# Expert down projection rewritten as three float32r products of high and low parts, with the split buffers overlaid on idle SBUF and the final load and store moved to the sync queue

A Trainium2 kernel in raw Bass, reviewed for correctness before it was run.

## The reference

~~~python
import jax, jax.numpy as jnp
from jax import lax
import numpy as np
D_MODEL = 1024
BATCH = 1
SEQ = 512
DEPTH = 1
CHUNK = 64
MEM_LEN = 256
MIX_DIM = D_MODEL
GLA_HEADS = 4
GLA_DV = MIX_DIM // 2 // GLA_HEADS
GLA_DK = GLA_DV // 2
GLA_GATE_RANK = 16
GLA_TAU = 16.0
SB_HEADS = 8
SB_HD = MIX_DIM // 2 // SB_HEADS
SB_BLOCK = 128
MEM_HEADS = 4
MEM_HD = D_MODEL // MEM_HEADS
N_EXPERTS = 32
TOP_K = 4
D_EXPERT = D_MODEL
SWIGLU_LIMIT = 7.0
SWIGLU_ALPHA = 1.702
EXPERT_BLOCK = 128
EPS = 1e-5
Q_G = GLA_HEADS * GLA_DK
V_G = GLA_HEADS * GLA_DV
SB_W = SB_HEADS * SB_HD
IN_SPLITS = (Q_G, Q_G, V_G, GLA_GATE_RANK, V_G, SB_W, SB_W, SB_W)
IN_DIM = sum(IN_SPLITS)
IN_OFFSETS = tuple(int(v) for v in np.cumsum(IN_SPLITS)[:-1])
kernel_name = "hybrid_gla_stickbreak_moe_block"
def rmsnorm(x, g):
    xf = x.astype(jnp.float32)
    y = xf * lax.rsqrt(jnp.mean(xf * xf, axis=-1, keepdims=True) + EPS)
    return (y * g.astype(jnp.float32)).astype(x.dtype)
def gla_group(q, k, v, log_a):
    B, S, H, dk = q.shape
    dv = v.shape[-1]
    nc = S // CHUNK
    qc = q.reshape(B, nc, CHUNK, H, dk)
    kc = k.astype(jnp.float32).reshape(B, nc, CHUNK, H, dk)
    vc = v.astype(jnp.float32).reshape(B, nc, CHUNK, H, dv)
    G = jnp.cumsum(log_a.astype(jnp.float32).reshape(B, nc, CHUNK, H, dk), axis=2)
    G_end = G[:, :, -1]
    k_dec = kc * jnp.exp(G_end[:, :, None] - G)
    U = jnp.einsum('bnshd,bnshv->bnhdv', k_dec, vc)
    decay = jnp.exp(G_end)
    def step(state, inp):
        d, u = inp
        state = d[..., None] * state + u
        return state, state
    init = jnp.zeros((B, H, dk, dv), jnp.float32)
    _, states = lax.scan(step, init, (jnp.moveaxis(decay, 1, 0), jnp.moveaxis(U, 1, 0)))
    states = jnp.moveaxis(states, 0, 1)
    o = jnp.einsum('bnthd,bnhdv->bnthv', qc.astype(jnp.float32), states)
    return o.reshape(B, S, H, dv).astype(q.dtype)
def stick_breaking_group(q, k, v):
    B, S, H, d = q.shape
    scale = d ** -0.5
    outs = []
    for i in range(S // SB_BLOCK):
        t0 = i * SB_BLOCK
        L = t0 + SB_BLOCK
        qb = q[:, t0:L]
        kb = k[:, :L]
        vb = v[:, :L].astype(jnp.float32)
        z = jnp.einsum('bthd,bshd->bhts', qb, kb).astype(jnp.float32) * scale
        t_pos = t0 + jnp.arange(SB_BLOCK)
        s_pos = jnp.arange(L)
        mask = s_pos[None, :] < t_pos[:, None]
        log_1mb = jnp.where(mask, jax.nn.log_sigmoid(-z), 0.0)
        suffix = lax.cumsum(log_1mb, axis=3, reverse=True) - log_1mb
        A = jnp.where(mask, jnp.exp(jax.nn.log_sigmoid(z) + suffix), 0.0)
        outs.append(jnp.einsum('bhts,bshd->bthd', A, vb))
    return jnp.concatenate(outs, axis=1).astype(q.dtype)
def memory_cross_attention(hq, m, w_mq, w_mk, w_mv, w_mo):
    B, S, _ = hq.shape
    M = m.shape[1]
    q = (hq @ w_mq).reshape(B, S, MEM_HEADS, MEM_HD)
    k = (m @ w_mk).reshape(B, M, MEM_HEADS, MEM_HD)
    v = (m @ w_mv).reshape(B, M, MEM_HEADS, MEM_HD)
    s = jnp.einsum('bthd,bmhd->bhtm', q, k).astype(jnp.float32) * (MEM_HD ** -0.5)
    p = jax.nn.softmax(s, axis=-1).astype(v.dtype)
    o = jnp.einsum('bhtm,bmhd->bthd', p, v).reshape(B, S, MEM_HEADS * MEM_HD)
    return o @ w_mo
def moe_ffn(h, w_router, b_router, w_gu, b_gu, w_down, b_down):
    B, S, D = h.shape
    N = B * S
    hf = h.reshape(N, D)
    logits = (hf @ w_router + b_router).astype(jnp.float32)
    top_vals, top_idx = lax.top_k(logits, TOP_K)
    gates = jax.nn.softmax(top_vals, axis=-1).astype(h.dtype)
    NK = N * TOP_K
    flat_e = top_idx.reshape(NK).astype(jnp.int32)
    flat_w = gates.reshape(NK)
    flat_tok = jnp.repeat(jnp.arange(N, dtype=jnp.int32), TOP_K)
    order = jnp.argsort(flat_e)
    sorted_e = flat_e[order]
    counts = jnp.bincount(flat_e, length=N_EXPERTS).astype(jnp.int32)
    padded = ((counts + EXPERT_BLOCK - 1) // EXPERT_BLOCK) * EXPERT_BLOCK
    pad_end = jnp.cumsum(padded)
    pad_start = pad_end - padded
    start = jnp.cumsum(counts) - counts
    rank = jnp.arange(NK, dtype=jnp.int32) - start[sorted_e]
    dest = pad_start[sorted_e] + rank
    n_blocks = -(-(NK + N_EXPERTS * (EXPERT_BLOCK - 1)) // EXPERT_BLOCK)
    M = n_blocks * EXPERT_BLOCK
    slot_tok = jnp.full((M,), N, jnp.int32).at[dest].set(flat_tok[order])
    slot_w = jnp.zeros((M,), h.dtype).at[dest].set(flat_w[order])
    block_start = jnp.arange(n_blocks, dtype=jnp.int32) * EXPERT_BLOCK
    block_expert = jnp.minimum(jnp.sum(block_start[:, None] >= pad_end[None, :], axis=1), N_EXPERTS - 1).astype(jnp.int32)
    h_pad = jnp.concatenate([hf, jnp.zeros((1, D), hf.dtype)], axis=0)
    xs = h_pad[slot_tok].reshape(n_blocks, EXPERT_BLOCK, D)
    def expert_block(args):
        xb, e = args
        gu = xb @ w_gu[e] + b_gu[e]
        gate, lin = gu[:, :D_EXPERT], gu[:, D_EXPERT:]
        gate = jnp.minimum(gate, SWIGLU_LIMIT)
        lin = jnp.clip(lin, -SWIGLU_LIMIT, SWIGLU_LIMIT)
        act = (lin + 1.0) * (gate * jax.nn.sigmoid(SWIGLU_ALPHA * gate))
        return act @ w_down[e] + b_down[e]
    ys = lax.map(expert_block, (xs, block_expert)).reshape(M, D) * slot_w[:, None]
    out = jax.ops.segment_sum(ys, slot_tok, num_segments=N + 1)[:N]
    return out.reshape(B, S, D)
def setup_inputs(seed: int = 0) -> dict:
    key = jax.random.key(seed)
    ks = jax.random.split(key, 24)
    def nrm(k, shape, scale):
        return jax.random.normal(k, shape, jnp.float32) * scale
    def gain(k, shape):
        return 1.0 + 0.05 * jax.random.normal(k, shape, jnp.float32)
    L = DEPTH
    return {
        'x': nrm(ks[0], (BATCH, SEQ, D_MODEL), 1.0),
        'mem': nrm(ks[1], (BATCH, MEM_LEN, D_MODEL), 1.0),
        'g_mix': gain(ks[2], (L, D_MODEL)),
        'w_in': nrm(ks[3], (L, D_MODEL, IN_DIM), D_MODEL ** -0.5),
        'w_gla_gate': nrm(ks[4], (L, GLA_GATE_RANK, Q_G), GLA_GATE_RANK ** -0.5),
        'b_gla_gate': nrm(ks[5], (L, Q_G), 0.5),
        'g_gla_head': gain(ks[6], (L, GLA_DV)),
        'w_out': nrm(ks[7], (L, MIX_DIM, D_MODEL), MIX_DIM ** -0.5),
        'g_mem_q': gain(ks[8], (L, D_MODEL)),
        'g_mem_kv': gain(ks[9], (L, D_MODEL)),
        'w_mq': nrm(ks[10], (L, D_MODEL, MEM_HEADS * MEM_HD), D_MODEL ** -0.5),
        'w_mk': nrm(ks[11], (L, D_MODEL, MEM_HEADS * MEM_HD), D_MODEL ** -0.5),
        'w_mv': nrm(ks[12], (L, D_MODEL, MEM_HEADS * MEM_HD), D_MODEL ** -0.5),
        'w_mo': nrm(ks[13], (L, MEM_HEADS * MEM_HD, D_MODEL), (MEM_HEADS * MEM_HD) ** -0.5),
        'g_ffn': gain(ks[14], (L, D_MODEL)),
        'w_router': nrm(ks[15], (L, D_MODEL, N_EXPERTS), D_MODEL ** -0.5),
        'b_router': nrm(ks[16], (L, N_EXPERTS), 0.01),
        'w_gu': nrm(ks[17], (L, N_EXPERTS, D_MODEL, 2 * D_EXPERT), D_MODEL ** -0.5),
        'b_gu': nrm(ks[18], (L, N_EXPERTS, 2 * D_EXPERT), 0.02),
        'w_down': nrm(ks[19], (L, N_EXPERTS, D_EXPERT, D_MODEL), D_EXPERT ** -0.5),
        'b_down': nrm(ks[20], (L, N_EXPERTS, D_MODEL), 0.02),
        'g_final': gain(ks[21], (D_MODEL,)),
    }
def reference(x, mem, g_mix, w_in, w_gla_gate, b_gla_gate, g_gla_head, w_out,
              g_mem_q, g_mem_kv, w_mq, w_mk, w_mv, w_mo,
              g_ffn, w_router, b_router, w_gu, b_gu, w_down, b_down, g_final):
    B, S, _ = x.shape
    for l in range(DEPTH):
        h = rmsnorm(x, g_mix[l])
        proj = h @ w_in[l]
        qg, kg, vg, glr, rg, qs, ks_, vs = jnp.split(proj, IN_OFFSETS, axis=-1)
        log_a = jax.nn.log_sigmoid((glr @ w_gla_gate[l] + b_gla_gate[l]).astype(jnp.float32)) / GLA_TAU
        o_gla = gla_group(qg.reshape(B, S, GLA_HEADS, GLA_DK) * (GLA_DK ** -0.5),
                          kg.reshape(B, S, GLA_HEADS, GLA_DK),
                          vg.reshape(B, S, GLA_HEADS, GLA_DV),
                          log_a.reshape(B, S, GLA_HEADS, GLA_DK))
        o_gla = rmsnorm(o_gla, g_gla_head[l]).reshape(B, S, V_G) * jax.nn.silu(rg)
        o_sb = stick_breaking_group(qs.reshape(B, S, SB_HEADS, SB_HD),
                                    ks_.reshape(B, S, SB_HEADS, SB_HD),
                                    vs.reshape(B, S, SB_HEADS, SB_HD)).reshape(B, S, SB_W)
        x = x + jnp.concatenate([o_gla, o_sb], axis=-1) @ w_out[l]
        x = x + memory_cross_attention(rmsnorm(x, g_mem_q[l]), rmsnorm(mem, g_mem_kv[l]),
                                       w_mq[l], w_mk[l], w_mv[l], w_mo[l])
        x = x + moe_ffn(rmsnorm(x, g_ffn[l]), w_router[l], b_router[l],
                        w_gu[l], b_gu[l], w_down[l], b_down[l])
    return rmsnorm(x, g_final)
_drawn_inputs = setup_inputs
def setup_inputs(seed=0):
    import zlib
    import numpy as np
    out = dict(_drawn_inputs(seed))
    spreads = {}
    factors = {'b_gu': 5.846, 'b_down': 6.682}
    for name, (base, spread) in spreads.items():
        noise = np.random.default_rng([zlib.crc32(name.encode()), seed]).standard_normal(out[name].shape)
        drawn = base * np.exp(spread * noise) if base else spread * noise
        out[name] = __import__('jax').numpy.asarray(drawn.astype(out[name].dtype))
    for name, factor in factors.items():
        out[name] = (out[name] * factor).astype(out[name].dtype)
    return out
~~~

## The kernel before

This version passed the check below.

Parts that the change does not touch are left out, as marked.

~~~python
from contextlib import ExitStack
import numpy as np
import concourse.bass as bass
from concourse import mybir
F32 = mybir.dt.float32
I32 = mybir.dt.int32
U32 = mybir.dt.uint32
ALU = mybir.AluOpType
ACT = mybir.ActivationFunctionType
AX = mybir.AxisListType
P = 128
T = 512
TT = T // P
D = 1024
KT = D // P
M = 256
MT_ = M // P
EPS = 1e-5
GLA_CHUNK = 64
N_CHUNKS = T // GLA_CHUNK
TAU = 16.0
SB_HEADS = 8
MEM_HEADS = 4
E = 32
K = 4
C = 96
OVER = T // C
MAX_ITEMS = E + T * K // C
COLS = MAX_ITEMS + 1
PADS = C
LIMIT = 7.0
ALPHA = 1.702
QG, KG, VG, GLR, RG, QS, KS, VS = 0, 256, 512, 1024, 1040, 1552, 2064, 2576
# ... lines 34 to 49 left out
FILL = [
# ... lines 51 to 59 left out
DVE_FILL = {"kg", "gz", "U", "rg", "O"}
def plan_banks():
# ... lines 62 to 100 left out
    for h in range(MEM_HEADS):
        for dt in range(2):
            plan.add(("oc", h, dt), "act" if dt else "dve")
    for i in range(TT):
        for half in range(2):
# ... lines 106 to 116 left out
SB_SEG = [(0, 0, 0), (1, 0, 512), (2, 0, 896), (2, 256, 1152)]
SB_COLS = 1280
def build(nc, x, mem, g_mix, w_in, w_gla_gate, b_gla_gate, g_gla_head, w_out, g_mem_q, g_mem_kv,
          w_mq, w_mk, w_mv, w_mo, g_ffn, w_router, b_router, w_gu, b_gu, w_down, b_down, g_final, out):
    plan = plan_banks()
    rows_dram = nc.dram_tensor("rows_scratch", [T, D], F32).ap()
    acc_dram = nc.dram_tensor("acc_scratch", [T + PADS, D], F32).ap()
    table_dram = nc.dram_tensor("table_scratch", [C * COLS, 2], F32).ap()
    with ExitStack() as ctx:
        def sb(name, shape, dt=F32):
            return ctx.enter_context(nc.sbuf_tensor(name, shape, dt))
        def sem(name):
            return ctx.enter_context(nc.semaphore(name))
        ring = sb("ring", [P, 6, 4096])
        scratch = ring[:, 4:6, :].rearrange("p a b -> p (a b)")
        X = sb("X", [P, TT, D])
        A = sb("A", [P, 4096])
        H = sb("H", [P, KT, T])
        MIX = sb("MIX", [P, KT, T])
        VSb = sb("VSb", [P, 2048])
        VGb = sb("VGb", [P, 2048])
        RGb = sb("RGb", [P, 2048])
        STb = sb("STb", [P, 2048])
        QGb = sb("QGb", [P, 1024])
        KDb = sb("KDb", [P, 1024])
        ident = sb("ident", [P, P])
        neg_tri = sb("neg_tri", [P, P])
        neg_ones = sb("neg_ones", [P, P])
        chunk_after = sb("chunk_after", [P, P])
        before = sb("before", [P, P])
        ones = sb("ones", [P, P])
        chunk_of = sb("chunk_of", [P, 2])
        one_col = sb("one_col", [P, 1])
        eps_col = sb("eps_col", [P, 1])
        bguT = sb("bguT", [P, 16, E])
        gcols = sb("gcols", [P, 4 * KT + 1])
        w_glr = sb("w_glr", [P, KT, 16])
        w_gate = sb("w_gate", [17, 256])
        ssq = sb("ssq", [P, 32])
        rstd = sb("rstd", [P, 32])
        decay = sb("decay", [P, 16])
        xn = A[:, :].rearrange("p (i d) -> p i d", i=TT)
        gain_rows = RGb[0:33, 0:P]
        bgu_rows = MIX[0:E, 0:4, :].rearrange("p a b -> p (a b)")
# ... lines 161 to 222 left out
        table = KDb[0:C, 0:2 * COLS].rearrange("p (n two) -> p n two", two=2)
        acc_row = KDb[0:C, 108:108 + COLS].bitcast(I32)
        src_row = KDb[0:C, 164:164 + COLS].bitcast(I32)
        item_expert = KDb[:, 220:220 + 64].bitcast(I32)
        n_items_i = KDb[:, 284:285].bitcast(I32)
        gather_idx = KDb[0:C, 286:287].bitcast(I32)
        scatter_idx = KDb[0:C, 287:288].bitcast(I32)
        gate_cur = KDb[0:C, 288:289]
        bias_cur = KDb[:, 296:312]
        src_f = KDb[0:C, 320:320 + COLS]
        x_rows = H[0:C, 0:2, :].rearrange("p a b -> p (a b)")
        y_rows = H[0:C, 2:4, :].rearrange("p a b -> p (a b)")
        g_fin = H[:, 4:6, :].rearrange("p a b -> p (a b)")
        fl = MIX[:, :, :].rearrange("p a b -> p (a b)")
        xsT = fl[:, 0:768].rearrange("p (k c) -> p k c", k=KT)
        actT = fl[:, 768:1536].rearrange("p (k c) -> p k c", k=KT)
        gate_h = fl[:, 1536:1920].rearrange("p (k c) -> p k c", k=4)
        lin_h = fl[:, 1920:2304].rearrange("p (k c) -> p k c", k=4)
        sig_h = fl[:, 2304:2688].rearrange("p (k c) -> p k c", k=4)
        psum = ctx.enter_context(nc.psum_tensor("psum", [P, 8, 512], F32))
        def bank(name):
            return psum[:, plan.bank[name], :]
        s_const = sem("constants_built")
        s_x = [sem(f"x_tile_loaded_{i}") for i in range(TT)]
        s_gain = sem("gain_rows_loaded")
        s_bgu = sem("b_gu_rows_loaded")
        s_small = sem("gla_small_loaded")
        s_mem = sem("mem_rows_loaded")
        s_route_w = sem("router_weights_loaded")
        s_bd = sem("b_down_loaded")
        s_gfin = sem("g_final_loaded")
        s_w = [sem(f"ring_slot_loaded_{s}") for s in range(6)]
        s_full = sem("psum_bank_filled")
        s_act_took = sem("bank_emptied_by_act")
        s_dve_took = sem("bank_emptied_by_dve")
# ... lines 258 to 279 left out
        s_prob = sem("probs_normalized")
        s_rowsout = sem("rows_stored")
        s_accinit = sem("accumulator_stored")
        s_x2b = sem("residual_with_bias_ready")
        s_negv = sem("top_value_negated")
        s_gexp = sem("gate_exp_ready")
        s_picks = sem("picks_ready")
        s_pay = sem("payload_ready")
        s_pref = sem("table_prefilled")
        s_tab = sem("table_scattered")
        s_tabl = sem("table_loaded")
        s_items = sem("items_ready")
        s_gidx = sem("gather_index_ready")
        s_xrow = sem("item_rows_gathered")
        s_xt = sem("item_rows_transposed")
        s_xs = sem("item_xT_ready")
        s_gu = sem("item_gu_bank_filled")
        s_gut = sem("item_gu_half_taken")
        s_gmin = sem("item_gate_clamped")
        s_sig = sem("item_exp_ready")
        s_actT = sem("item_act_half_ready")
        s_d0 = sem("item_down_first_half_used")
        s_y = sem("item_y_filled")
        s_gcur = sem("item_gate_column_ready")
        s_yrow = sem("item_y_rows_ready")
        s_sidx = sem("scatter_index_ready")
        s_scat = sem("item_rows_added")
        s_mstep = sem("item_dve_step")
        s_final = sem("final_tile_loaded")
        s_fss = sem("final_square_sum_ready")
        s_fout = sem("final_rows_ready")
        s_out = sem("output_stored")
        class Chain:
            def __init__(self, engine, semaphore):
                self.engine, self.sem, self.n = engine, semaphore, 0
            def inc(self, ins):
                self.n += 1
                ins.then_inc(self.sem, 1)
            def wait(self):
                self.engine.wait_ge(self.sem, self.n)
            def link(self, ins):
                self.inc(ins)
                self.wait()
        def wait_filled(eng, name):
# ... lines 324 to 330 left out
        LOADS = [
# ... lines 332 to 340 left out
        LOADED = [sum(s == l[0] for l in LOADS) for s in range(6)]
        SLOT_FREED = {0: ("qm", 3), 1: ("qm", 7), 2: ("y2", 3, 0), 3: ("y2", 3, 1),
                      4: ("oc", 3, 1), 5: ("oc", 3, 1)}
        def wait_slot(eng, s, nth):
            eng.wait_ge(s_w[s], 16 * nth)
        ITEM = [(0, "gate0"), (1, "lin0"), (4, "gate1"), (5, "lin1"), (2, "down0"), (3, "down1")]
        def chunk_source(e, what):
# ... lines 348 to 356 left out
            return w_down[0, e, h:h + 512, :].rearrange("(k p) c -> p k c", p=P)
        def chunk_place(s, what):
            if what.startswith("down"):
                return ring[:, s, :].rearrange("p (k c) -> p k c", k=4)
            return slot(s)
        block = ctx.enter_context(nc.Block())
        @block.sync
        def _(sp):
            for i in range(TT):
                sp.dma_start(X[:, i, :], x[0, i * P:(i + 1) * P, :]).then_inc(s_x[i], 16)
            for s, src, after in LOADS:
                if after is not None:
                    wait_filled(sp, after)
                sp.dma_start(slot(s), src).then_inc(s_w[s], 16)
            for s, what in ITEM:
                wait_filled(sp, SLOT_FREED[s])
                sp.dma_start(chunk_place(s, what), chunk_source(0, what)).then_inc(s_w[s], 16)
            sp.wait_ge(s_items, 1)
            n = sp.value_load(n_items_i[0:1, 0:1], min_val=E, max_val=MAX_ITEMS)
            with sp.Fori(1, n) as t:
                e = sp.value_load(item_expert[0:1, bass.ds(t, 1)], min_val=0, max_val=E - 1)
                for j, (s, what) in enumerate(ITEM):
                    if j < 4:
                        sp.wait_ge(s_gu, 4 * t - 3 + j)
                    elif j == 4:
                        sp.wait_ge(s_d0, t)
                    else:
                        sp.wait_ge(s_y, t)
                    sp.dma_start(chunk_place(s, what), chunk_source(e, what)).then_inc(s_w[s], 16)
        @block.tensor
        def _(pe):
            mm = nc.tensor.matmul
            def begin(name):
                b = plan.before[name]
                if b is not None:
                    wait_emptied(pe, b)
                return bank(name)
            def done(last):
                last.then_inc(s_full, 1)
            def contract(dst, lhs, rhs):
                for k in range(KT):
                    last = mm(dst, lhsT=lhs(k), rhs=rhs(k), start=k == 0, stop=k == KT - 1)
                return last
            pe.wait_ge(s_const, 1)
            pe.wait_ge(s_gain, 80)
            b = begin(("gcols",))
            done(nc.tensor.transpose(b[:, 0:33], gain_rows, ident[0:33, 0:33]))
            def transpose_rows(stage, src, count):
                for k in range(KT):
# ... lines 406 to 411 left out
                    done(last)
            transpose_rows("hT", xn, 0)
            for k in range(KT):
                wait_emptied(pe, ("hT", k))
# ... lines 416 to 433 left out
            def fill(g):
                kind = g[0]
                b = begin(g)
                if kind == "qg":
                    j = g[1]
                    wait_slot(pe, 3, 1)
                    done(contract(b, lambda k: slot(3)[:, k, j * P:(j + 1) * P], lambda k: H[:, k, :]))
                elif kind == "kg":
                    i = g[1]
                    pe.wait_ge(s_small, 48)
                    contract(b[:, 0:16], lambda k: H[:, k, i * P:(i + 1) * P], lambda k: w_glr[:, k, :])
                    done(contract(b[:, 16:272], lambda k: H[:, k, i * P:(i + 1) * P],
                                  lambda k: slot(3)[:, k, 256:512]))
                elif kind == "vg":
                    i = g[1]
                    wait_slot(pe, 0, 2)
# ... lines 450 to 624 left out
            for h in range(MEM_HEADS):
                for mt in range(MT_):
                    wait_emptied(pe, ("pT", h, mt))
                for dt in range(2):
                    b = begin(("oc", h, dt))
                    for mt in range(MT_):
                        o = h * 256 + dt * P
                        last = mm(b, lhsT=vm[:, mt, o:o + P], rhs=probsT[:, h, mt, :],
                                  start=mt == 0, stop=mt == 1)
                    done(last)
            for dt in range(2):
                wait_emptied(pe, ("oc", 3, dt))
            project_out("y2", 4, tuple(range(KT)))
            transpose_rows("h3T", xn, 2 * TT)
            for k in (6, 7):
                wait_emptied(pe, ("h3T", k))
# ... lines 641 to 651 left out
            for i in range(TT):
                for i2 in range(i + 1):
                    mm(b[:, i * E:(i + 1) * E], lhsT=(before if i2 == i else ones)[:, :],
                       rhs=picks[:, i2, :], start=i2 == 0, stop=i2 == i)
            for i in range(TT):
                last = mm(b[:, TT * E:(TT + 1) * E], lhsT=ones[:, :], rhs=picks[:, i, :], start=i == 0,
                          stop=i == TT - 1)
            done(last)
# ... lines 660 to 663 left out
            for i in range(TT):
                for half in range(2):
                    b = begin(("bd", i, half))
                    done(mm(b, lhsT=gate_eT[i * E:(i + 1) * E, :],
                            rhs=bdown[i * E:(i + 1) * E, half * 512:(half + 1) * 512],
                            start=True, stop=True))
            wait_emptied(pe, ("bd", 3, 1))
            def item_transpose(t):
                pe.wait_ge(s_xrow, 16 * (t + 1))
                for k in range(KT):
                    last = nc.tensor.transpose(psum[:, 4 + k // 4, (k % 4) * C:(k % 4 + 1) * C],
                                               x_rows[:, k * P:(k + 1) * P], ident[0:C, 0:C])
                last.then_inc(s_xt, 1)
            def item_up(t):
                first = isinstance(t, int)
                pe.wait_ge(s_xs, t + 1)
                for j, (s, _) in enumerate(ITEM[:4]):
                    pe.wait_ge(s_w[s], 16 * (LOADED[s] + 1 + t))
                    if not first:
                        pe.wait_ge(s_gut, 2 * t - 1 + j // 2)
                    for f in range(4):
                        for k in range(KT):
                            last = mm(psum[:, j, f * C:(f + 1) * C], lhsT=slot(s)[:, k, f * P:(f + 1) * P],
                                      rhs=xsT[:, k, :], start=k == 0, stop=k == KT - 1)
                    last.then_inc(s_gu, 1)
            def item_down(t, first=False):
                if not first:
                    pe.wait_ge(s_yrow, t)
                for fk in range(KT):
                    s = ITEM[4 + fk // 4][0]
                    if fk % 4 == 0:
                        pe.wait_ge(s_actT, 2 * t + 1 + fk // 4)
                        pe.wait_ge(s_w[s], 16 * (LOADED[s] + 1 + t))
                    for half in range(2):
                        last = mm(psum[0:C, 6 + half, :], lhsT=actT[:, fk, :],
                                  rhs=chunk_place(s, "down")[:, fk % 4, half * 512:(half + 1) * 512],
                                  start=fk == 0, stop=fk == KT - 1)
                    if fk == 3:
                        last.then_inc(s_d0, 1)
                last.then_inc(s_y, 1)
            pe.wait_ge(s_items, 1)
            n = pe.value_load(n_items_i[0:1, 0:1], min_val=E, max_val=MAX_ITEMS)
            item_transpose(0)
            item_up(0)
            item_transpose(1)
            item_down(0, first=True)
            with pe.Fori(1, n) as t:
                item_up(t)
                item_transpose(t + 1)
                item_down(t)
        @block.scalar
        def _(act):
            ch = Chain(act, s_act)
            go = nc.scalar.activation
            nc.scalar.preload_act_table_set("natural_log_exp_and_others")
            for n, g in enumerate((g_mix, g_mem_q, g_mem_kv, g_ffn)):
                act.dma_start(gain_rows[n * KT:(n + 1) * KT, :],
                              g[0, :].rearrange("(k p) -> k p", p=P)).then_inc(s_gain, 16)
# ... lines 722 to 735 left out
            def norm_rows(base, col):
                for i in range(TT):
                    base(i)
                    ch.link(go(xn[:, i, :], X[:, i, :], ACT.Square, accum_out=ssq[:, col + i:col + i + 1]))
                    ch.link(power_half(rstd[:, col + i:col + i + 1], ssq[:, col + i:col + i + 1], D))
                    go(xn[:, i, :], X[:, i, :], ACT.Copy,
                       scale=rstd[:, col + i:col + i + 1]).then_inc(s_xn, 1)
            act.wait_ge(s_const, 1)
            def x_loaded(i):
                act.wait_ge(s_x[i], 16)
            norm_rows(x_loaded, 0)
            def scaled_by_gain(name, dst, gain, k):
                wait_filled(act, name)
                took(name, go(dst, bank(name), ACT.Copy, scale=gcols[:, gain * KT + k:gain * KT + k + 1]))
            wait_emptied(act, ("gcols",))
            for k in range(1, KT, 2):
                scaled_by_gain(("hT", k), H[:, k, :], 0, k)
            for j in (1, 3):
                wait_filled(act, ("qs", j))
                took(("qs", j), go(qsT[:, j, :], bank(("qs", j)), ACT.Copy, scale=0.125))
            for j in (1, 3):
                wait_filled(act, ("ks", j))
                took(("ks", j), go(ksT[:, j, :], bank(("ks", j)), ACT.Copy))
            wait_filled(act, ("bgu",))
            took(("bgu",), go(bguT[:, :, :].rearrange("p f e -> p (f e)"), bank(("bgu",)), ACT.Copy))
            for i in (1, 3):
                wait_filled(act, ("vs", i))
# ... lines 763 to 854 left out
            for c in (1, 3):
                wait_filled(act, ("km", c))
                took(("km", c), go(kmT[:, 2 * c:2 * c + 2, :].rearrange("p a b -> p (a b)"),
                                   bank(("km", c)), ACT.Copy))
            for mi in range(MT_):
                wait_filled(act, ("vm", mi, 1))
                took(("vm", mi, 1), go(vm[:, mi, 512:1024], bank(("vm", mi, 1)), ACT.Copy))
            wait_filled(act, ("mT", 3))
            for q in range(TT):
# ... lines 864 to 867 left out
            for j in (1, 3, 5, 7):
                wait_filled(act, ("qm", j))
                took(("qm", j), go(qmT[:, j, :], bank(("qm", j)), ACT.Copy, scale=1.0 / 16.0))
            for i in range(TT):
                for hp in range(2):
# ... lines 873 to 882 left out
            for h in range(MEM_HEADS):
                wait_filled(act, ("pT", h, 1))
                took(("pT", h, 1), go(probsT[:, h, 1, :], bank(("pT", h, 1)), ACT.Copy))
            for h in range(MEM_HEADS):
                wait_filled(act, ("oc", h, 1))
                took(("oc", h, 1), go(MIX[:, 2 * h + 1, :], bank(("oc", h, 1)), ACT.Copy))
            def res2(i):
                act.wait_ge(s_res, TT + i + 1)
            wait_filled(act, ("y2", 0, 0))
            norm_rows(res2, 8)
            for i in range(TT):
                act.wait_ge(s_xn, 2 * TT + i + 1)
                act.dma_start(rows_dram[i * P:(i + 1) * P, :], xn[:, i, :]).then_inc(s_rowsout, 16)
            for k in range(1, KT, 2):
                scaled_by_gain(("h3T", k), H[:, k, :], 3, k)
            act.wait_ge(s_negv, 1)
            for i in range(TT):
                ins = go(gate4[:, i, :], top_v[:, i, 0:K], ACT.Exp, bias=neg_v0[:, i:i + 1],
                         accum_out=gsum[:, i:i + 1])
                if i < TT - 1:
                    ch.inc(ins)
            ins.then_inc(s_gexp, 1)
            for i in range(TT):
                act.wait_ge(s_x2b, i + 1)
                act.dma_start(acc_dram[i * P:(i + 1) * P, :], X[:, i, :]).then_inc(s_accinit, 16)
            act.dma_start(g_fin, g_final.rearrange("(a d) -> a d", a=1).broadcast_to([P, D]))\
                .then_inc(s_gfin, 16)
            def item(t):
                first = isinstance(t, int)
                for half in range(2):
                    act.wait_ge(s_gmin, 2 * t + 1 + half)
                    if not (first and half == 0):
                        act.wait_ge(s_actT, 2 * t + half)
                    go(sig_h, gate_h, ACT.Exp, scale=-ALPHA).then_inc(s_sig, 1)
                if not first:
                    act.wait_ge(s_yrow, t)
                go(gate_cur, table[:, bass.ds(t, 1), 1], ACT.Copy).then_inc(s_gcur, 1)
                act.wait_ge(s_gcur, t + 1)
                act.wait_ge(s_y, t + 1)
                if not first:
                    act.wait_ge(s_scat, 16 * t)
                go(y_rows.rearrange("p (a b) -> p a b", a=2), psum[0:C, 6:8, :], ACT.Copy,
                   scale=gate_cur).then_inc(s_yrow, 1)
            act.wait_ge(s_items, 1)
            n = act.value_load(n_items_i[0:1, 0:1], min_val=E, max_val=MAX_ITEMS)
            item(0)
            with act.Fori(1, n) as t:
                item(t)
            act.wait_ge(s_scat, 16 * n)
            for i in range(TT):
                act.dma_start(X[:, i, :], acc_dram[i * P:(i + 1) * P, :]).then_inc(s_final, 16)
                act.wait_ge(s_final, 16 * (i + 1))
            for i in range(TT):
                ch.link(go(xn[:, i, :], X[:, i, :], ACT.Square, accum_out=ssq[:, i:i + 1]))
                power_half(rstd[:, i:i + 1], ssq[:, i:i + 1], D).then_inc(s_fss, 1)
            for i in range(TT):
                act.wait_ge(s_fout, i + 1)
                act.dma_start(out[0, i * P:(i + 1) * P, :], xn[:, i, :]).then_inc(s_out, 16)
            act.wait_ge(s_out, 16 * TT)
        @block.vector
        def _(dve):
            ch = Chain(dve, s_dve)
            v = nc.vector
            n_took = [0]
            def took(name, ins):
                assert plan.taker[name] == "dve"
                n_took[0] += 1
                assert plan.emptied(name) == n_took[0], name
                ins.then_inc(s_dve_took, 1)
            def copy_out(name, dst, scale=None):
                wait_filled(dve, name)
                if scale is None:
                    took(name, v.tensor_copy(dst, bank(name)))
                else:
                    took(name, v.tensor_scalar(dst, bank(name), scale, None, ALU.mult))
            wait_filled(dve, ("gcols",))
            took(("gcols",), v.tensor_copy(gcols[:, :], bank(("gcols",))[:, 0:33]))
# ... lines 960 to 968 left out
            def sb_softplus(h):
                dve.wait_ge(s_sbln, h + 1)
                b0 = 3 * (h % 2)
                w, s_ = sb_w[h % 2], sb_sp[h % 2]
                ch.inc(v.scalar_tensor_tensor(s_[:, 0:512], psum[:, b0, :], 0.0, w[:, 0:512],
                                              ALU.max, ALU.add))
                v.scalar_tensor_tensor(s_[:, 512:SB_COLS].rearrange("p (a b) -> p a b", a=2),
                                       psum[:, b0 + 1:b0 + 3, 0:384], 0.0,
                                       w[:, 512:SB_COLS].rearrange("p (a b) -> p a b", a=2),
                                       ALU.max, ALU.add).then_inc(s_sbsp, 1)
            def gla_gate(tp):
# ... lines 980 to 982 left out
                for i in (2 * tp, 2 * tp + 1):
                    for h in range(4):
                        c = 16 + 4 * i + h
                        ins = v.scalar_tensor_tensor(og[:, i, h, :], og[:, i, h, :], rstd[:, c:c + 1],
                                                     rg[:, i, h * P:(h + 1) * P], ALU.mult, ALU.mult)
                        if (i % 2, h) != (1, 3):
                            ch.inc(ins)
                ins.then_inc(s_og, 1)
            def fill(g):
                if plan.taker[g] != "dve":
                    if g == ("gs", 1):
                        for j in range(2):
                            wait_emptied(dve, ("gs", j))
                        for i in range(2):
                            ins = v.tensor_tensor(kd[:, 2 * i:2 * i + 2, :], kd[:, 2 * i:2 * i + 2, :],
                                                  kg[:, 2 * i:2 * i + 2, 16:272], ALU.mult)
                            if i == 0:
                                ch.inc(ins)
# ... lines 1001 to 1018 left out
                elif kind == "gz":
                    j = g[1]
                    took(g, v.tensor_copy(log_a[:, 2 * j:2 * j + 2, :].rearrange("p i c -> p (i c)"), b))
                    if j == 1:
                        la = log_a.rearrange("p i c -> p (i c)")
                        dve.wait_ge(s_gzln, 1)
                        v.scalar_tensor_tensor(la, la, 0.0, KDb[:, :], ALU.min,
                                               ALU.subtract).then_inc(s_loga, 1)
                elif kind == "U":
                    if g[1] % 2 == 0:
# ... lines 1029 to 1103 left out
            def normalize(i):
# ... lines 1105 to 1107 left out
                v.tensor_tensor(probs[:, i, :, :], probs[:, i, :, :],
                                row_sum[:, 4 * i:4 * i + 4].unsqueeze(2).broadcast_to([P, 4, M]),
                                ALU.mult).then_inc(s_prob, 1)
            for i in range(TT):
                for hp in range(2):
# ... lines 1113 to 1135 left out
            ch.wait()
            v.tensor_single_scalar(neg_v0, top_v[:, :, 0], -1.0, ALU.mult).then_inc(s_negv, 1)
            for i in range(TT):
                ch.inc(v.max_index(top_i[:, i, :].bitcast(U32), top_v[:, i, :], logits[:, i, :]))
# ... lines 1140 to 1150 left out
            ch.link(v.tensor_tensor(oh_gate, onehot, gate4.rearrange("p i k -> p (i k)").unsqueeze(2)
                                    .broadcast_to([P, 16, E]), ALU.mult))
            ch.link(v.reduce_sum(gate_e, oh_gate.rearrange("p (i k) e -> p i e k", i=TT), AX.X))
            dve.sem_inc(s_picks, 1)
# ... lines 1155 to 1162 left out
            for j in range(2, OVER + 1):
                ch.link(v.scalar_tensor_tensor(over_e, count, float(C * j), over_e, ALU.is_gt, ALU.add))
            ch.link(v.tensor_tensor(over_m, earlier_e, over_e.unsqueeze(1).broadcast_to([P, E, E]), ALU.mult))
            ch.link(v.reduce_sum(over_before, over_m, AX.X))
            ch.link(v.tensor_tensor(over_upto, over_before, over_e, ALU.add))
            ch.link(v.tensor_single_scalar(block_f, rk, float(C), ALU.is_ge))
            for j in range(2, OVER + 1):
                ch.link(v.scalar_tensor_tensor(block_f, rk, float(C * j), block_f, ALU.is_ge, ALU.add))
            ch.link(v.scalar_tensor_tensor(slot_f, block_f, float(-C), rk, ALU.mult, ALU.add))
            ch.link(v.tensor_single_scalar(has_f, block_f, 1.0, ALU.is_ge))
            ch.link(v.tensor_tensor(item_f, block_f, over_before.unsqueeze(1).broadcast_to([P, TT, E]), ALU.add))
            ch.link(v.tensor_tensor(item_f, item_f, iota_e.unsqueeze(1).broadcast_to([P, TT, E]),
                                    ALU.subtract))
            ch.link(v.tensor_single_scalar(item_f, item_f, float(E - 1), ALU.add))
            ch.link(v.tensor_tensor(item_f, item_f, has_f, ALU.mult))
            ch.link(v.tensor_tensor(item_f, item_f, iota_e.unsqueeze(1).broadcast_to([P, TT, E]), ALU.add))
            ch.link(v.scalar_tensor_tensor(slot_f, slot_f, float(COLS), item_f, ALU.mult, ALU.add))
            for i in range(TT):
                ch.inc(v.tensor_tensor(oh_dest[:, K * i:K * i + K, :], onehot[:, K * i:K * i + K, :],
                                       slot_f[:, i, :].unsqueeze(1).broadcast_to([P, K, E]), ALU.mult))
            ch.wait()
            ch.link(v.reduce_sum(dest_f, oh_dest, AX.X))
# ... lines 1185 to 1195 left out
            ch.inc(v.tensor_copy(item_expert[:, 0:MAX_ITEMS], item_e[:, 0:MAX_ITEMS]))
            ch.link(v.tensor_copy(n_items_i, n_items_f))
            for i in range(TT):
                for half in range(2):
                    wait_filled(dve, ("bd", i, half))
                    o = half * 512
                    took(("bd", i, half), v.tensor_tensor(X[:, i, o:o + 512], X[:, i, o:o + 512],
                                                          bank(("bd", i, half)), ALU.add))
                dve.wait_ge(s_dve_took, n_took[0])
                dve.sem_inc(s_x2b, 1)
            dve.wait_ge(s_tabl, 16)
            ch.inc(v.tensor_copy(acc_row, table[:, :, 0]))
            ch.link(v.tensor_scalar_min(src_f, table[:, :, 0], float(T - 1)))
            ch.link(v.tensor_copy(src_row, src_f))
            dve.sem_inc(s_items, 1)
            PER_ITEM = 13
            def item(t):
                first = isinstance(t, int)
                steps = [0]
                def link(ins):
                    steps[0] += 1
                    ins.then_inc(s_mstep, 1)
                    dve.wait_ge(s_mstep, PER_ITEM * t + steps[0])
                e = 0 if first else dve.value_load(item_expert[0:1, bass.ds(t, 1)], min_val=0, max_val=E - 1)
                dve.wait_ge(s_xt, t + 1)
                gb = gcols[:, 3 * KT:4 * KT]
                for u in range(2):
                    ins = v.tensor_tensor(xsT[:, 4 * u:4 * u + 4, :],
                                          psum[:, 4 + u, 0:4 * C].rearrange("p (k c) -> p k c", k=4),
                                          gb[:, 4 * u:4 * u + 4].unsqueeze(2).broadcast_to([P, 4, C]),
                                          ALU.mult)
                    if u == 0:
                        steps[0] += 1
                        ins.then_inc(s_mstep, 1)
                ins.then_inc(s_xs, 1)
                link(v.tensor_copy(bias_cur, bguT[:, :, bass.ds(e, 1)].rearrange("p f o -> p (f o)")))
                for half in range(2):
                    gbank = psum[:, 2 * half, 0:4 * C].rearrange("p (k c) -> p k c", k=4)
                    lbank = psum[:, 2 * half + 1, 0:4 * C].rearrange("p (k c) -> p k c", k=4)
                    bg = bias_cur[:, 4 * half:4 * half + 4].unsqueeze(2).broadcast_to([P, 4, C])
                    bl = bias_cur[:, 8 + 4 * half:12 + 4 * half].unsqueeze(2).broadcast_to([P, 4, C])
                    dve.wait_ge(s_gu, 4 * t + 2 * half + 1)
                    link(v.tensor_tensor(gate_h, gbank, bg, ALU.add))
                    v.tensor_scalar_min(gate_h, gate_h, LIMIT).then_inc(s_gmin, 1)
                    dve.wait_ge(s_gu, 4 * t + 2 * half + 2)
                    v.tensor_tensor(lin_h, lbank, bl, ALU.add).then_inc(s_gut, 1)
                    dve.wait_ge(s_gut, 2 * t + half + 1)
                    link(v.tensor_scalar(lin_h, lin_h, LIMIT, -LIMIT, ALU.min, ALU.max))
                    dve.wait_ge(s_sig, 2 * t + half + 1)
                    link(v.tensor_scalar_add(sig_h, sig_h, 1.0))
                    link(v.reciprocal(sig_h, sig_h))
                    link(v.tensor_tensor(gate_h, gate_h, sig_h, ALU.mult))
                    if half == 0 and not first:
                        dve.wait_ge(s_y, t)
                    ins = v.scalar_tensor_tensor(actT[:, 4 * half:4 * half + 4, :], lin_h, 1.0, gate_h,
                                                 ALU.add, ALU.mult)
                    ins.then_inc(s_actT, 1)
                    dve.wait_ge(s_actT, 2 * t + half + 1)
                assert steps[0] <= PER_ITEM
                while steps[0] < PER_ITEM:
                    steps[0] += 1
                    dve.sem_inc(s_mstep, 1)
            n = dve.value_load(n_items_i[0:1, 0:1], min_val=E, max_val=MAX_ITEMS)
            item(0)
            with dve.Fori(1, n) as t:
                item(t)
            dve.wait_ge(s_gfin, 16)
            for i in range(TT):
                dve.wait_ge(s_fss, i + 1)
                v.scalar_tensor_tensor(xn[:, i, :], X[:, i, :], rstd[:, i:i + 1], g_fin, ALU.mult,
                                       ALU.mult).then_inc(s_fout, 1)
        @block.gpsimd
        def _(pool):
# ... lines 1269 to 1335 left out
            def gather(t):
                if isinstance(t, int) and t == 0:
                    ch.link(g.tensor_copy(gather_idx, src_row[:, 0:1]))
                else:
                    pool.wait_ge(s_xt, t)
                    g.tensor_copy(gather_idx, src_row[:, bass.ds(t, 1)]).then_inc(s_gidx, 1)
                pool.wait_ge(s_rowsout, 16 * TT)
                if not (isinstance(t, int) and t == 0):
                    pool.wait_ge(s_gidx, t)
# ... lines 1345 to 1347 left out
            def scatter(t):
                if not (isinstance(t, int) and t == 0):
                    pool.wait_ge(s_scat, 16 * t)
                g.tensor_copy(scatter_idx, acc_row[:, bass.ds(t, 1)]).then_inc(s_sidx, 1)
                pool.wait_ge(s_accinit, 16 * TT)
                pool.wait_ge(s_sidx, t + 1)
                pool.wait_ge(s_yrow, t + 1)
                g.indirect_dma_start(out=acc_dram[:, :],
                                     out_offset=bass.IndirectOffsetOnAxis(scatter_idx, 0),
                                     in_=y_rows, in_offset=None, compute_op=ALU.add).then_inc(s_scat, 16)
            gather(0)
            gather(1)
            scatter(0)
            with pool.Fori(1, n) as t:
                gather(t + 1)
                scatter(t)
            pool.wait_ge(s_scat, 16 * n)
_INS = ["x", "mem", "g_mix", "w_in", "w_gla_gate", "b_gla_gate", "g_gla_head", "w_out", "g_mem_q",
        "g_mem_kv", "w_mq", "w_mk", "w_mv", "w_mo", "g_ffn", "w_router", "b_router", "w_gu", "b_gu",
        "w_down", "b_down", "g_final"]
def kernel(**inputs):
# ... lines 1369 to 1372 left out
    for name in _INS:
        a = np.ascontiguousarray(inputs[name])
        arrays[f"in_{name}"] = a
        args.append(nc.dram_tensor(f"in_{name}", a.shape, mybir.dt.from_np(a.dtype), kind="ExternalInput").ap())
    args.append(nc.dram_tensor("out", (1, T, D), F32, kind="ExternalOutput").ap())
# ... lines 1378 to 1381 left out
~~~

## The change

The down projection of each expert item ran as plain fp32 matmuls straight from the ring slots. This version splits the weights and the activations into a float32r high part and a float32r remainder, and sums hi·hi, hi·lo and lo·hi in PSUM, which aims at faster matmuls at nearly fp32 accuracy. ScalarE makes the weight high parts and VectorE the low parts, into buffers laid over `X`, `A`, the four value buffers, `QGb` and the tail of `H`. Because the slots are now emptied by the split rather than by the matmuls, the sync engine refills them on `s_whi` and `s_wlo`, and it also takes over the closing load and store.

~~~diff
--- before.py
+++ after.py
@@ -2,8 +2,9 @@
 import numpy as np
 import concourse.bass as bass
 from concourse import mybir
 F32 = mybir.dt.float32
+F32R = mybir.dt.float32r
 I32 = mybir.dt.int32
 U32 = mybir.dt.uint32
 ALU = mybir.AluOpType
 ACT = mybir.ActivationFunctionType
@@ -128,16 +129,20 @@
         def sem(name):
             return ctx.enter_context(nc.semaphore(name))
         ring = sb("ring", [P, 6, 4096])
         scratch = ring[:, 4:6, :].rearrange("p a b -> p (a b)")
+        x_at = nc.sbuf_base
         X = sb("X", [P, TT, D])
         A = sb("A", [P, 4096])
+        h_at = nc.sbuf_base
         H = sb("H", [P, KT, T])
         MIX = sb("MIX", [P, KT, T])
+        v_at = nc.sbuf_base
         VSb = sb("VSb", [P, 2048])
         VGb = sb("VGb", [P, 2048])
         RGb = sb("RGb", [P, 2048])
         STb = sb("STb", [P, 2048])
+        q_at = nc.sbuf_base
         QGb = sb("QGb", [P, 1024])
         KDb = sb("KDb", [P, 1024])
         ident = sb("ident", [P, P])
         neg_tri = sb("neg_tri", [P, P])
@@ -234,12 +239,16 @@
         y_rows = H[0:C, 2:4, :].rearrange("p a b -> p (a b)")
         g_fin = H[:, 4:6, :].rearrange("p a b -> p (a b)")
         fl = MIX[:, :, :].rearrange("p a b -> p (a b)")
         xsT = fl[:, 0:768].rearrange("p (k c) -> p k c", k=KT)
-        actT = fl[:, 768:1536].rearrange("p (k c) -> p k c", k=KT)
+        act_f = fl[:, 768:1152].rearrange("p (k c) -> p k c", k=4)
         gate_h = fl[:, 1536:1920].rearrange("p (k c) -> p k c", k=4)
         lin_h = fl[:, 1920:2304].rearrange("p (k c) -> p k c", k=4)
         sig_h = fl[:, 2304:2688].rearrange("p (k c) -> p k c", k=4)
+        wd_hi = nc.alloc_sbuf_tensor_at("wd_hi", [P, KT, D], F32R, offset=x_at)
+        wd_lo = nc.alloc_sbuf_tensor_at("wd_lo", [P, KT, D], F32R, offset=v_at)
+        act_hi = nc.alloc_sbuf_tensor_at("act_hi", [P, KT, C], F32R, offset=h_at + 3 * D * 4)
+        act_lo = nc.alloc_sbuf_tensor_at("act_lo", [P, KT, C], F32R, offset=q_at)
         psum = ctx.enter_context(nc.psum_tensor("psum", [P, 8, 512], F32))
         def bank(name):
             return psum[:, plan.bank[name], :]
         s_const = sem("constants_built")
@@ -297,16 +306,16 @@
         s_gut = sem("item_gu_half_taken")
         s_gmin = sem("item_gate_clamped")
         s_sig = sem("item_exp_ready")
         s_actT = sem("item_act_half_ready")
-        s_d0 = sem("item_down_first_half_used")
+        s_whi = sem("item_down_hi_ready")
+        s_wlo = sem("item_down_lo_ready")
         s_y = sem("item_y_filled")
         s_gcur = sem("item_gate_column_ready")
         s_yrow = sem("item_y_rows_ready")
         s_sidx = sem("scatter_index_ready")
         s_scat = sem("item_rows_added")
         s_mstep = sem("item_dve_step")
-        s_final = sem("final_tile_loaded")
         s_fss = sem("final_square_sum_ready")
         s_fout = sem("final_rows_ready")
         s_out = sem("output_stored")
         class Chain:
@@ -377,13 +386,19 @@
                 e = sp.value_load(item_expert[0:1, bass.ds(t, 1)], min_val=0, max_val=E - 1)
                 for j, (s, what) in enumerate(ITEM):
                     if j < 4:
                         sp.wait_ge(s_gu, 4 * t - 3 + j)
-                    elif j == 4:
-                        sp.wait_ge(s_d0, t)
                     else:
-                        sp.wait_ge(s_y, t)
+                        sp.wait_ge(s_whi, 4 * t - 6 + 2 * (j - 3))
+                        sp.wait_ge(s_wlo, 4 * t - 6 + 2 * (j - 3))
                     sp.dma_start(chunk_place(s, what), chunk_source(e, what)).then_inc(s_w[s], 16)
+            sp.wait_ge(s_scat, 16 * n)
+            for i in range(TT):
+                sp.dma_start(X[:, i, :], acc_dram[i * P:(i + 1) * P, :]).then_inc(s_x[i], 16)
+            for i in range(TT):
+                sp.wait_ge(s_fout, i + 1)
+                sp.dma_start(out[0, i * P:(i + 1) * P, :], xn[:, i, :]).then_inc(s_out, 16)
+            sp.wait_ge(s_out, 16 * TT)
         @block.tensor
         def _(pe):
             mm = nc.tensor.matmul
             def begin(name):
@@ -689,18 +704,18 @@
             def item_down(t, first=False):
                 if not first:
                     pe.wait_ge(s_yrow, t)
                 for fk in range(KT):
-                    s = ITEM[4 + fk // 4][0]
                     if fk % 4 == 0:
                         pe.wait_ge(s_actT, 2 * t + 1 + fk // 4)
-                        pe.wait_ge(s_w[s], 16 * (LOADED[s] + 1 + t))
-                    for half in range(2):
-                        last = mm(psum[0:C, 6 + half, :], lhsT=actT[:, fk, :],
-                                  rhs=chunk_place(s, "down")[:, fk % 4, half * 512:(half + 1) * 512],
-                                  start=fk == 0, stop=fk == KT - 1)
-                    if fk == 3:
-                        last.then_inc(s_d0, 1)
+                    if fk % 2 == 0:
+                        pe.wait_ge(s_whi, 4 * t + fk // 2 + 1)
+                        pe.wait_ge(s_wlo, 4 * t + fk // 2 + 1)
+                    for n, (a, w) in enumerate(((act_hi, wd_hi), (act_hi, wd_lo), (act_lo, wd_hi))):
+                        for half in range(2):
+                            last = mm(psum[0:C, 6 + half, :], lhsT=a[:, fk, :],
+                                      rhs=w[:, fk, half * 512:(half + 1) * 512],
+                                      start=fk == 0 and n == 0, stop=fk == KT - 1 and n == 2)
                 last.then_inc(s_y, 1)
             pe.wait_ge(s_items, 1)
             n = pe.value_load(n_items_i[0:1, 0:1], min_val=E, max_val=MAX_ITEMS)
             item_transpose(0)
@@ -909,8 +924,15 @@
                 .then_inc(s_gfin, 16)
             def item(t):
                 first = isinstance(t, int)
                 for half in range(2):
+                    if not first and half == 0:
+                        act.wait_ge(s_y, t)
+                    s = ITEM[4 + half][0]
+                    act.wait_ge(s_w[s], 16 * (LOADED[s] + 1 + t))
+                    for u in range(2):
+                        go(wd_hi[:, 4 * half + 2 * u:4 * half + 2 * u + 2, :],
+                           chunk_place(s, "down")[:, 2 * u:2 * u + 2, :], ACT.Copy).then_inc(s_whi, 1)
                     act.wait_ge(s_gmin, 2 * t + 1 + half)
                     if not (first and half == 0):
                         act.wait_ge(s_actT, 2 * t + half)
                     go(sig_h, gate_h, ACT.Exp, scale=-ALPHA).then_inc(s_sig, 1)
@@ -922,24 +944,19 @@
                 if not first:
                     act.wait_ge(s_scat, 16 * t)
                 go(y_rows.rearrange("p (a b) -> p a b", a=2), psum[0:C, 6:8, :], ACT.Copy,
                    scale=gate_cur).then_inc(s_yrow, 1)
+            act.wait_ge(s_rowsout, 16 * TT)
+            act.wait_ge(s_accinit, 16 * TT)
             act.wait_ge(s_items, 1)
             n = act.value_load(n_items_i[0:1, 0:1], min_val=E, max_val=MAX_ITEMS)
             item(0)
             with act.Fori(1, n) as t:
                 item(t)
-            act.wait_ge(s_scat, 16 * n)
-            for i in range(TT):
-                act.dma_start(X[:, i, :], acc_dram[i * P:(i + 1) * P, :]).then_inc(s_final, 16)
-                act.wait_ge(s_final, 16 * (i + 1))
-            for i in range(TT):
+            for i in range(TT):
+                act.wait_ge(s_x[i], 32)
                 ch.link(go(xn[:, i, :], X[:, i, :], ACT.Square, accum_out=ssq[:, i:i + 1]))
                 power_half(rstd[:, i:i + 1], ssq[:, i:i + 1], D).then_inc(s_fss, 1)
-            for i in range(TT):
-                act.wait_ge(s_fout, i + 1)
-                act.dma_start(out[0, i * P:(i + 1) * P, :], xn[:, i, :]).then_inc(s_out, 16)
-            act.wait_ge(s_out, 16 * TT)
         @block.vector
         def _(dve):
             ch = Chain(dve, s_dve)
             v = nc.vector
@@ -1207,9 +1224,9 @@
             ch.inc(v.tensor_copy(acc_row, table[:, :, 0]))
             ch.link(v.tensor_scalar_min(src_f, table[:, :, 0], float(T - 1)))
             ch.link(v.tensor_copy(src_row, src_f))
             dve.sem_inc(s_items, 1)
-            PER_ITEM = 13
+            PER_ITEM = 16
             def item(t):
                 first = isinstance(t, int)
                 steps = [0]
                 def link(ins):
@@ -1233,8 +1250,15 @@
                     gbank = psum[:, 2 * half, 0:4 * C].rearrange("p (k c) -> p k c", k=4)
                     lbank = psum[:, 2 * half + 1, 0:4 * C].rearrange("p (k c) -> p k c", k=4)
                     bg = bias_cur[:, 4 * half:4 * half + 4].unsqueeze(2).broadcast_to([P, 4, C])
                     bl = bias_cur[:, 8 + 4 * half:12 + 4 * half].unsqueeze(2).broadcast_to([P, 4, C])
+                    s = ITEM[4 + half][0]
+                    for u in range(2):
+                        dve.wait_ge(s_whi, 4 * t + 2 * half + u + 1)
+                        k = 4 * half + 2 * u
+                        v.tensor_tensor(wd_lo[:, k:k + 2, :], chunk_place(s, "down")[:, 2 * u:2 * u + 2, :],
+                                        wd_hi[:, k:k + 2, :].bitcast(F32), ALU.subtract)\
+                            .then_inc(s_wlo, 1)
                     dve.wait_ge(s_gu, 4 * t + 2 * half + 1)
                     link(v.tensor_tensor(gate_h, gbank, bg, ALU.add))
                     v.tensor_scalar_min(gate_h, gate_h, LIMIT).then_inc(s_gmin, 1)
                     dve.wait_ge(s_gu, 4 * t + 2 * half + 2)
@@ -1244,13 +1268,12 @@
                     dve.wait_ge(s_sig, 2 * t + half + 1)
                     link(v.tensor_scalar_add(sig_h, sig_h, 1.0))
                     link(v.reciprocal(sig_h, sig_h))
                     link(v.tensor_tensor(gate_h, gate_h, sig_h, ALU.mult))
-                    if half == 0 and not first:
-                        dve.wait_ge(s_y, t)
-                    ins = v.scalar_tensor_tensor(actT[:, 4 * half:4 * half + 4, :], lin_h, 1.0, gate_h,
-                                                 ALU.add, ALU.mult)
-                    ins.then_inc(s_actT, 1)
+                    hi, lo = (a[:, 4 * half:4 * half + 4, :] for a in (act_hi, act_lo))
+                    link(v.scalar_tensor_tensor(act_f, lin_h, 1.0, gate_h, ALU.add, ALU.mult))
+                    link(v.tensor_copy(hi, act_f))
+                    v.tensor_tensor(lo, act_f, hi.bitcast(F32), ALU.subtract).then_inc(s_actT, 1)
                     dve.wait_ge(s_actT, 2 * t + half + 1)
                 assert steps[0] <= PER_ITEM
                 while steps[0] < PER_ITEM:
                     steps[0] += 1
~~~

## The check

The check is the build for the chip, then a run in the instruction-level simulator with its race detector on. The run must end, and the outputs must be finite and agree with the reference within bounds. The ways it can end:

A. it passes
B. a data race: two accesses to the same memory (SBUF, PSUM or DRAM) that nothing orders, a PSUM bank conflict among them
C. a semaphore race: a wait that different increments can meet, or an increment or clear that is not ordered with a wait and can change what the wait sees
D. deadlock or hang: instructions wait on each other for ever, whether the build finds the cycle, the simulator stops, or the run times out
E. NaN or inf turns up in an output or on the way
F. wrong values: finite, but they differ from the reference by more than the check allows
G. a read of memory that was never written or still holds another tile's data, or an access out of bounds
H. the build refuses the kernel: no space, an operand or instruction that the hardware rules do not allow, or a check of the builder such as low-precision accumulation
I. the chip stops the program with an error

## The review, before the run

**Refill of ring slots 2 and 3 (highest risk).** ScalarE and VectorE are now the readers of these slots, and sync writes them by DMA. ScalarE reads them in `go(wd_hi[...], chunk_place(s, "down")[...], ACT.Copy).then_inc(s_whi, 1)`. VectorE reads them in the subtract that increments `s_wlo`.

Each semaphore gains 4 per item, two per half. PE agrees with this: `pe.wait_ge(s_whi, 4 * t + fk // 2 + 1)`.

To overwrite slot 2 in trip t, item t-1 must have finished half 0, so the count must be 4(t-1)+2 = 4t-2. Slot 3 needs 4t.

The code waits for `4 * t - 6 + 2 * (j - 3)`. With j=4 this is 4t-4, and with j=5 it is 4t-2. Both are one half short. At t=1 the slot 2 wait is `>= 0`, which orders nothing.

Another edge might cover the gap. The last earlier wait on sync is `s_gu >= 4t`, the end of item t-1's up projection.
- PE's `item_up` waits on `s_xs`, the up slots' `s_w` and `s_gut` of the item before. None of these follows the split of item t-1.
- VectorE raises `s_xs` before its low-part subtracts.
- - ScalarE's copies of item 0 out of slot 2 depend on `s_w`, `s_items` and its own earlier work.

So the DMA for item 1 into slot 2 is unordered with ScalarE's and VectorE's reads of item 0. It is also unordered with item 0's own DMA into the slot, since sync has learned nothing that follows `s_w[2]`. Slot 3 is the same: count 2 covers only half 0, while half 1 reads slot 3.

Timing may hide this for slot 2, because the up matmuls are long. Slot 3 is closer, since VectorE reaches half 1 only after the half 0 chain. A detector that works by ordering should report it either way.

A second effect is that two DMAs can share `s_w[2]` in flight. The Trainium skill's DMA page says partial completions of the later one can then fill the earlier one's count. This is a semaphore hazard with the same cause, but the slot write conflicts before the late increment lands.

**Overlays.**
- `wd_hi` is 32 KiB per partition, exactly `X` plus `A`. ScalarE now waits for `s_rowsout` and `s_accinit`, so both stores have read their sources.
- `wd_lo` is 32 KiB, exactly VSb to STb. VectorE writes it after taking every `bd` bank and after `s_tabl`, so the routing readers visible here are done.
- `act_hi` takes floats 3072 to 3840 of `H`, clear of `g_fin` at 2048 to 3072 and of the row buffers.
- `act_lo` takes 768 of 1024 floats of `QGb`. The loop's index data is in `KDb`.

The omitted view definitions leave some doubt about these overlays.

**Reuse between items.** The old `s_y` wait on VectorE is gone. ScalarE waits `s_y >= t` before writing `wd_hi`, and VectorE waits `s_whi >= 4t+1`, so `wd_lo`, `act_hi` and `act_lo` are covered. VectorE's reads of `wd_hi` precede `s_wlo`, which PE awaits.

**Counts.** VectorE's steps are 2 plus 7 per half, which is 16 and equals `PER_ITEM`. PE's accumulation starts at fk=0, n=0 and stops at fk=7, n=2, per bank.

**Deadlock.** The waits of ScalarE, VectorE and PE follow program order without a cycle. The short sync waits cannot block.

**Tail.** Sync waits `s_scat >= 16n`, which follows the last PE read of `wd_hi`. `s_x[i] >= 32` is the second load of each tile. The stores wait on `s_fout`.

**Dtypes and numerics.** The float32r operands are written by instructions with float32r outputs and read back through a fp32 bitcast. Dropping lo·lo is small.

The least trusted place is the pair of sync waits on `s_whi` and `s_wlo`.

Chances: A 8%, B 73%, C 9%, D 1%, E 1%, F 2%, G 2%, H 4%, I 0%.

Forecast: B.

## The result

The version failed with a data race.

~~~text
RaceCondition: Single-core race (core 0)
WRITE(ring) without proper synchronization with prior op READ(ring) which is DVE instruction #231, but this WRITE is only synchronized with DVE instructions through #229. The current op is SDMA packets on HWDGE queue of SP (qSPDynamicHW) engines 0,1,2,3,4,5,6,7,8,9,10,11,12,13,14,15 (#30 on engine 0).
Prior Instruction I-2988 : DVE TensorTensor wait:S[item_down_hi_ready]>=1 out=[dt.float32r@wd_lo_50_set:[[8192, 128], [1, 2048]]] in=[dt.float32@ring_set+8192:[[24576, 128], [1, 2048]], dt.float32@wd_hi_49_set:[[8192, 128], [1, 2048]]] op=AluOpType.subtract  update:S[item_down_lo_ready]++1
Current Instruction I-170 :  SP DMACopy out=[dt.float32@ring_set+8192:[[24576, 128], [1024, 4], [1, 1024]], R64[SP_bcreg0_lo:SP_bcreg0_hi]] in=[dt.float32@in_w_down_set:R[SP_tmp_168][[1024, 128], [131072, 4], [1, 1024]], R64[SP_bcreg0_lo:SP_bcreg0_hi]] queue=qSPDynamicHW mode=Copy oob_is_err=True cce_op=AluOpType.bypass single_packet=False ant_dge_precooked=True  update:S[ring_slot_loaded_2]+=16
~~~

## The repair

A later version passed the same check. Against the failing version:

~~~diff
--- before.py
+++ after.py
@@ -382,20 +382,20 @@
                 sp.dma_start(chunk_place(s, what), chunk_source(0, what)).then_inc(s_w[s], 16)
             sp.wait_ge(s_items, 1)
             n = sp.value_load(n_items_i[0:1, 0:1], min_val=E, max_val=MAX_ITEMS)
             with sp.Fori(1, n) as t:
                 e = sp.value_load(item_expert[0:1, bass.ds(t, 1)], min_val=0, max_val=E - 1)
                 for j, (s, what) in enumerate(ITEM):
                     if j < 4:
                         sp.wait_ge(s_gu, 4 * t - 3 + j)
                     else:
-                        sp.wait_ge(s_whi, 4 * t - 6 + 2 * (j - 3))
-                        sp.wait_ge(s_wlo, 4 * t - 6 + 2 * (j - 3))
+                        sp.wait_ge(s_whi, 4 * t - 4 + 2 * (j - 3))
+                        sp.wait_ge(s_wlo, 4 * t - 4 + 2 * (j - 3))
                     sp.dma_start(chunk_place(s, what), chunk_source(e, what)).then_inc(s_w[s], 16)
             sp.wait_ge(s_scat, 16 * n)
             for i in range(TT):
                 sp.dma_start(X[:, i, :], acc_dram[i * P:(i + 1) * P, :]).then_inc(s_x[i], 16)
             for i in range(TT):
                 sp.wait_ge(s_fout, i + 1)
                 sp.dma_start(out[0, i * P:(i + 1) * P, :], xn[:, i, :]).then_inc(s_out, 16)
             sp.wait_ge(s_out, 16 * TT)
         @block.tensor
~~~

## Why

**The fault.** The sync engine refills the two down-projection slots too early. For `j` of 4 and 5 it waits with `sp.wait_ge(s_whi, 4 * t - 6 + 2 * (j - 3))` and the same value on `s_wlo`.

Each half of an item raises each semaphore by 2, so an item raises each by 4. Before trip t may overwrite slot 2 (`j` = 4), item t-1 must have finished its half 0, which is a count of 4(t-1) + 2 = 4t - 2. Slot 3 (`j` = 5) needs half 1 as well, which is 4t. The code asks for 4t - 4 and 4t - 2, so both waits are 2 short. In trip t = 1 the slot 2 wait is for 0, which is met at once.

**How the message comes about.** The prior instruction reads `ring_set+8192`. A slot is 4096 floats, so this is the start of slot 2. It waits for `S[item_down_hi_ready]>=1`, and `4 * t + 2 * half + u + 1` is 1 only for t = 0, half 0, u = 0. It is therefore the first low-part subtract of `item(0)`, and its update takes `s_wlo` to 1.

The current instruction is a DMA into slot 2 from `in_w_down_set` at a register address, so it is the refill inside `sp.Fori`. It must be trip 1: trip 2 would have waited for `s_wlo >= 4`, which covers this read.

In trip 1 the last effective wait of sync before that DMA is `s_gu >= 4`. PE raises `s_gu` in `item_up(0)` after waiting for `s_xs`. VectorE raises `s_xs` on the second `xsT` multiply, then issues the `bias_cur` copy, then the subtract. The subtract is two instructions after the one that raises `s_xs`. That fits "only synchronized with DVE instructions through #229" against a read at #231, if the tool numbers these instructions in sequence.

**The repair.** The two changed lines wait for `4 * t - 4 + 2 * (j - 3)`, which is 4t - 2 for slot 2 and 4t for slot 3. In trip 1 these are 2 and 4. The wait on `s_wlo` orders the refill after VectorE's subtracts and, since each subtract first waits for `s_whi` at the same count, after ScalarE's copies out of the slot too; the wait on `s_whi` states that second order directly.

This is a cure, because the DMA now cannot be issued until every reader of the slot has completed. It adds no cycle: the split of item t-1 waits on slots loaded before trip t and on work of item t-1 and earlier items, not on the refill held back. The version passed the same check.

The diff touches nothing else. The overlaid buffers, `PER_ITEM = 16`, the float32r operands and the moved final load and store play no part in the failure.

**Not settled.** The message names only VectorE's read of slot 2. ScalarE's reads of slot 2 and both engines' reads of slot 3 were equally short of a wait by the arithmetic, but no message above shows them. Nothing shows whether the failing version would have given wrong numbers, or whether its two DMAs on `s_w[2]` could have been in flight together.

## On a chip

It could do harm: a refill that arrives early puts the next expert's weights in the slot while ScalarE or VectorE is still splitting the current ones, which gives silently wrong `wd_hi` or `wd_lo`. This rests on the code, where no edge orders the two, and on the Trainium skill's page "Trainium Architecture — The Big Picture", which says engines run in parallel and synchronise only through semaphores. Whether chip timing would bring the two together is not shown; the simulator met the read before the write.

## The review in hindsight

The review was right in letter, cause and place. The deciding step was to derive the needed count from the increments, "the count must be 4(t-1)+2 = 4t-2. Slot 3 needs 4t", and to set it against what the line gives: 4t-4 and 4t-2.

It then looked for another edge that might cover the gap and closed that way with "VectorE raises `s_xs` before its low-part subtracts." The tool's message agrees: sync was known to be ordered with VectorE only up to a point just before the subtract.

It judged slot 3 closer to a collision in time, while the reported conflict is on slot 2. That does not contradict it, since it also said that a detector that works by ordering should report the fault whatever the timing.

Its doubt over the overlays is answered as far as the check goes: the repaired version keeps them and passes.

## What to carry to other kernels

When the last reader of a DMA buffer moves to another engine, rework the refill wait from the new increments: for trip t, write down the count after the final read of trip t-1 and compare it with the wait for the first trip in real numbers. A wait that comes out as zero in the first trip orders nothing in that trip. Then follow every other semaphore the refilling engine has waited on, and see whether its increment comes before or after the read. If the buffer has two readers, see that the refill is ordered after both, by a wait on each or through a wait that one makes on the other.
